# A change to a kernel

A Trainium2 kernel in raw Bass. Each change is traced through the code before it is run; then its result is given, and at the end why.

## The inputs

From the reference program:

~~~python
D_MODEL = 1024
BATCH = 1
SEQ = 256
DEPTH = 2
N_A = DEPTH // 2
N_B = DEPTH - N_A
CONV_W = 3
N_HEADS = 8
HEAD_DIM = D_MODEL // N_HEADS
BLOCK = 256
TOPK = 3
Q_CHUNK = 32
ROT_DIM = HEAD_DIM // 4
ROPE_THETA = 500000.0
MEM_LEN = 256
MEM_HEADS = 4
MEM_HEAD_DIM = D_MODEL // MEM_HEADS
D_FF = ((8 * D_MODEL + 3 * 256 - 1) // (3 * 256)) * 256
EPS = 1e-6
DEPTH_2 = 1
DN_HEADS = 8
DN_HEAD_DIM = 128
DN_WIDTH = DN_HEADS * DN_HEAD_DIM
CONV_K = 5
CHUNK = 64
MLA_HEADS = 8
Q_LORA = 512
KV_LORA = 256
NOPE_DIM = 128
ROPE_DIM = 64
V_DIM = 128
QK_DIM = NOPE_DIM + ROPE_DIM
MLA_WIDTH = MLA_HEADS * V_DIM
ROPE_THETA_2 = 10000.0
Q_BLOCK = 128
N_EXPERTS = 16
CAPACITY_FACTOR = 2
D_EXPERT = 1024
N_BRANCHES = 2
N_MOD = 6
IN_SPLITS = (3 * DN_WIDTH,
             DN_WIDTH,
             2 * DN_HEADS,
             2 * DN_HEADS,
             Q_LORA,
             KV_LORA,
             ROPE_DIM,
             N_BRANCHES * D_MODEL)
N_IN = sum(IN_SPLITS)
def setup_inputs(seed=0):
    out = dict(first_inputs(seed))
    for name, value in second_inputs(seed + 1).items():
        if name != "x":
            out[name + "_2"] = value
    return out
def setup_inputs(seed=0):
    import zlib
    import numpy as np
    out = dict(_drawn_inputs(seed))
    spreads = {}
    factors = {'norm_mem': 8.0,
     'norm_memkv': 8.0,
     'norm_ffn': 3.278,
     'norm_final': 2.714,
     'kv_norm': 8.0,
     'b_mod_2': 4.165,
     'g_mix_2': 5.612,
     'a_log_2': 2.745,
     'dn_o_gain_2': 8.0,
     'q_gain_2': 8.0,
     'w_uq_2': 3.131,
     'kv_gain_2': 8.0,
     'g_ffn_2': 5.005}
    for name, (base, spread) in spreads.items():
        noise = np.random.default_rng([zlib.crc32(name.encode()), seed]).standard_normal(out[name].shape)
        drawn = base * np.exp(spread * noise) if base else spread * noise
        out[name] = __import__('jax').numpy.asarray(drawn.astype(out[name].dtype))
    for name, factor in factors.items():
        out[name] = (out[name] * factor).astype(out[name].dtype)
    return out
~~~

## The kernel

This version passes the check below. Parts that the changes do not touch are left out, as marked.

~~~python
import math
import concourse.bass as bass
import numpy as np
from concourse import mybir
ALU = mybir.AluOpType
ACT = mybir.ActivationFunctionType
F32 = mybir.dt.float32
F32R = mybir.dt.float32r
I32 = mybir.dt.int32
AX_X = mybir.AxisListType.X
P = 128
EPS = 1e-6
RING = 4
LANDED = 2 * 16
AHEAD = 2
CHUNK_W = 2048
BANK = 512
SEQ = 256
D = 1024
KT = D // P
TT = SEQ // P
D_FF = 2816
FT = D_FF // P
ROT = 32
# ... lines 25 to 40 left out
        self.sem, self.n, self.ops = sem, 0, []
        self.chain, self.links = chain, 0
    def do(self, fn, *after):
        self.n += 1
        def run(e):
            for sem, value in after:
                e.wait_ge(sem, value)
            fn(e).then_inc(self.sem, 1)
        self.ops.append(run)
        return (self.sem, self.n)
# ... lines 51 to 54 left out
        self.e, self.sem, self.base, self.k = e, sem, base, 0
# ... lines 56 to 59 left out
    def link_but_one(self, ins, last=False):
# ... lines 61 to 64 left out
def build(nc, A, out):
    sbuf_at = {}
    top = [0]
    def place(name, shape, dt, offset=None):
        size = 4 * int(np.prod(shape[1:]))
        if offset is None:
            offset = top[0]
            top[0] += (size + 31) // 32 * 32
        sbuf_at[name] = offset
        return nc.alloc_sbuf_tensor_at(name, list(shape), dt, offset=BASE + offset)
    BASE = (nc.sbuf_base + 63) // 64 * 64
    S = {n: nc.alloc_semaphore(n) for n in (
        "pe_done", "act_done", "dve_done", "pool_done", "sp_done",
        "pe_chain", "act_chain", "dve_chain", "pool_chain",
        "hi_ready", "lo_ready", "chunk_used", "act_evac", "dve_evac")}
# ... lines 80 to 85 left out
    bank = [nc.alloc_psum_tensor(f"bank{b}", [P, BANK], F32) for b in range(8)]
    G = bank[:4]
    X = bank[4:]
# ... lines 89 to 91 left out
    side = [place(f"w_mod{s}", [P, 2, D], F32) for s in range(RING)]
    x = place("x", [P, TT, D], F32)
    h_hi = place("h_hi", [P, KT, SEQ], F32R)
    h_lo = place("h_lo", [P, KT, SEQ], F32R)
    xn = place("xn", [P, TT, D], F32)
# ... lines 97 to 102 left out
    swap1 = place("swap1", [ROT, ROT], F32)
    swap2 = place("swap2", [ROPE_2, ROPE_2], F32)
    rope1 = place("rope1", [ROT, 2, SEQ], F32)
    rope2 = place("rope2", [ROPE_2, 2, SEQ], F32)
    a_hi = place("a_hi", [P, FT, SEQ], F32R)
    a_lo = place("a_lo", [P, FT, SEQ], F32R)
    invf = place("invf", [ROPE_2, 2], F32)
    F0 = top[0]
    class Stream:
        n = 0
# ... lines 113 to 118 stand in the diff
    def act_evacs():
# ... lines 120 to 125 stand in the diff
        def store(e):
            for w in waits:
# ... lines 128 to 131 left out
        with nc.Block() as block:
            for engine, queue in ((block.tensor, pe), (block.scalar, act), (block.vector, dve),
                                  (block.gpsimd, pool), (block.sync, sp)):
                def run(e, queue=queue):
                    for op in queue.ops:
# ... lines 137 to 143 stand in the diff
                    body(i * RING + u, u)
        else:
            full = 0
        for c in range(full * RING, n):
            body(c, c % RING)
# ... lines 149 to 151 left out
        (dst, src), = parts
# ... lines 153 to 157 left out
    def load_chunks(n, source, base):
        def run(e):
            def one(c, u):
                slot = (base + u) % RING
                m = base + c
                e.wait_ge(S["chunk_used"], m + 1)
                for dst, src in halves(source(c, raw[slot])):
                    e.dma_start(dst, src).then_inc(raw_in[slot], 16)
            loop(e, n, one)
        sp.raw(run)
    def hi_split(e, m, slot):
        e.wait_ge(raw_in[slot], (m - slot) * (LANDED // RING) + LANDED)
        e.wait_ge(S["chunk_used"], m + 1)
        w = width_of(m)
        e.activation(whi[slot][:, 0:w], raw[slot][:, 0:w], ACT.Copy).then_inc(S["hi_ready"], 1)
    def lo_split(e, m, slot):
        e.wait_ge(S["hi_ready"], m + 1)
        e.wait_ge(S["chunk_used"], m + 1)
# ... lines 176 to 178 left out
    def first_splits():
        for m in range(AHEAD):
# ... lines 181 to 210 stand in the diff
            if isinstance(c, int) and c + AHEAD >= n + follow:
                return
            split(e, m, (base + u + AHEAD) % RING)
        def runner(split, chunk, waits, sem, evbase, links, chain):
            def run(e):
                def one(c, u):
                    splits(e, c, u, split)
                    if chunk is not None:
                        if isinstance(c, int) and c == 0:
                            for s_, v_ in waits:
# ... lines 221 to 229 stand in the diff
            return run
        act.raw(runner(hi_split, act_chunk, act_ready, S["act_evac"], ea, act_links,
# ... lines 232 to 241 left out
    tiles_of = {}
    def wait_tile(e, k):
        if st.tiles is not None and (k == 0 or st.tiles[k] != st.tiles[k - 1]):
            e.wait_ge(*st.tiles[k])
    def cols(W, width=256, first=0):
        K = W.shape[0]
        v = W.rearrange("(k p) n -> p k n", p=P)
        k = K // P
        def source(c, slot):
            return [(slot[:, 0:k * width].rearrange("p (k n) -> p k n", k=k),
                     v[:, :, bass.ds(c * width + first, width)])]
        return source
    def fm_chunk(bh, bl, width=256, kts=KT):
        def chunk(e, c, u, slot):
            for f in range(width // P):
                dst = G[u][:, f * SEQ:(f + 1) * SEQ]
                for k in range(kts):
                    if f == 0:
                        wait_tile(e, k)
                    lo, hi_ = k * width + f * P, k * width + (f + 1) * P
                    e.matmul(dst, whi[slot][:, lo:hi_], bh[:, k, :], start=(k == 0), stop=False)
                    e.matmul(dst, whi[slot][:, lo:hi_], bl[:, k, :], start=False, stop=False)
                    ins = e.matmul(dst, wlo[slot][:, lo:hi_], bh[:, k, :], start=False,
                                   stop=(k == kts - 1))
            return ins
        return chunk
    def tm_chunk(bh, bl, width=256, kts=KT):
        def chunk(e, c, u, slot):
            for t in range(TT):
                dst = G[u][:, t * width:(t + 1) * width]
                for k in range(kts):
                    if t == 0:
                        wait_tile(e, k)
                    xs = slice(t * P, (t + 1) * P)
                    w0, w1 = whi[slot][:, k * width:(k + 1) * width], wlo[slot][:, k * width:(k + 1) * width]
                    e.matmul(dst, bh[:, k, xs], w0, start=(k == 0), stop=False)
                    e.matmul(dst, bh[:, k, xs], w1, start=False, stop=False)
                    ins = e.matmul(dst, bl[:, k, xs], w0, start=False, stop=(k == kts - 1))
            return ins
        return chunk
# ... lines 282 to 290 stand in the diff
            d = dst[:, :, bass.ds(c * width, width)]
            return e.tensor_tensor(d, d, G[u][:, :].rearrange("p (t n) -> p t n", t=TT), ALU.add)
# ... lines 293 to 297 left out
    for n_, k_ in VROWS:
# ... lines 299 to 302 left out
    def col(name, k=0):
        return vcol[:, vat[name] + k:vat[name] + k + 1]
    misc = nc.alloc_semaphore("vectors_in")
    x_in = nc.alloc_semaphore("x_in")
    pos_in = nc.alloc_semaphore("positions_in")
# ... lines 308 to 310 left out
    def load_x(e):
        e.dma_start(x[:, :, :], A["x"][0].rearrange("(t p) d -> p t d", p=P)).then_inc(x_in, 16)
    act.raw(load_x)
    def load_vectors(e):
        for n_, k_ in VROWS:
# ... lines 316 to 335 left out
    for sw, n_ in ((swap1, ROT), (swap2, ROPE_2)):
# ... lines 337 to 344 left out
    for n_ in range(4):
        act.raw(lambda e, n_=n_: e.activation(small[:, 160 + n_:161 + n_], neg_half[:, 0:1], ACT.Copy).then_inc(S["act_evac"], 1))
        act.raw(lambda e, n_=n_: e.activation(small[:, 164 + n_:165 + n_], neg_half[:, 0:1], ACT.Copy).then_inc(S["chunk_used"], 1))
        dve.raw(lambda e, n_=n_: e.memset(small[:, 168 + n_:169 + n_], 0.0).then_inc(S["dve_evac"], 1))
        dve.raw(lambda e, n_=n_: e.memset(small[:, 172 + n_:173 + n_], 0.0).then_inc(S["lo_ready"], 1))
    xfree = {0: None, 1: None, 2: None, 3: None}
# ... lines 351 to 357 stand in the diff
        a_ = dve.do(lambda e: e.tensor_tensor_reduce(
# ... lines 359 to 370 stand in the diff
    def turn_rows(src, ready):
        toks = []
        for j in range(KT // 2):
            w = list(ready) + [t_id] + ([xfree[j]] if xfree[j] else [])
            for kk in range(2):
                for t_ in range(TT):
                    k = 2 * j + kk
                    tp = pe.do(lambda e, j=j, kk=kk, k=k, t_=t_: e.transpose(
                        X[j][:, kk * SEQ + t_ * P:kk * SEQ + (t_ + 1) * P],
                        src[:, t_, k * P:(k + 1) * P], ident[:, :]), *w)
# ... lines 381 to 398 stand in the diff
                continue
            xt = ht_f[:, j % 2, :, :]
            war = [tls[2 * j - 4]] if j >= 2 else []
            for kk in range(2):
                k = 2 * j + kk
                te = dve.do(lambda e, j=j, kk=kk, k=k, xt=xt: e.tensor_scalar(
                    xt[:, kk, :], X[j][:, kk * SEQ:(kk + 1) * SEQ], gain(k), bias(k), ALU.mult, ALU.add), tp, *also, *war)
            xfree[j] = te
            th = act.do(lambda e, j=j, xt=xt: e.activation(h_hi[:, 2 * j:2 * j + 2, :], xt, ACT.Copy), te, *free)
            tl = dve.do(lambda e, j=j, xt=xt: e.tensor_tensor(
                h_lo[:, 2 * j:2 * j + 2, :], xt, h_hi[:, 2 * j:2 * j + 2, :].bitcast(F32), ALU.subtract), th)
            tls += [tl, tl]
        tiles_of[tls[-1]] = tls
        return tls[-1]
# ... lines 413 to 421 stand in the diff
            b = h % 2
            w = list(ready) + ([xfree[b]] if xfree[b] else []) + ([t_soft[h - 2]] if h >= 2 else [])
            tok = None
            for t_ in range(TT):
                tok = pe.do(lambda e, h=h, t_=t_, b=b: score(e, h, t_, X[b][:, t_ * SEQ:(t_ + 1) * SEQ]), *w)
# ... lines 427 to 487 left out
        ts = scores(0)
        tp = softmax(0, ts)
# ... lines 490 to 495 stand in the diff
            tl = values(h, tc)
            tls += [tl] * kts
        tiles_of[tl] = tls
        xfree[0] = xfree[1] = t_soft[heads - 1]
        return tl
    xn_rope = place("xn_rope", [P, KT, SEQ], F32, offset=sbuf_at["xn"])
    qT = place("qT", [P, KT, SEQ], F32, offset=F0)
    kT = place("kT", [P, KT, SEQ], F32, offset=F0 + 8192)
    vv = place("vv", [P, TT, D], F32, offset=F0 + 16384)
    mem = place("mem", [P, TT, D], F32, offset=F0 + 24640)
    pb0 = place("pb0", [P, TT, SEQ], F32, offset=F0 + 32832)
    pb1 = place("pb1", [P, TT, SEQ], F32, offset=F0 + 34880)
    ptb = place("ptb", [P, 2, SEQ], F32, offset=F0 + 38976)
    ht_f = place("ht_f", [P, 2, 2, SEQ], F32, offset=F0 + 38976)
    bc_flat = place("bc_flat", [P, 2 * KT * SEQ], F32, offset=F0)
# ... lines 511 to 514 left out
    causal = place("causal", [P, TT, SEQ], F32, offset=F0 + 36928)
    silu_g = place("silu_g", [P, 2, SEQ], F32, offset=F0)
    prod_g = place("prod_g", [P, 2, SEQ], F32, offset=F0 + 2048)
    KEEP = F0 + 43072
    MW = D // 4
    cw = place("cw", [P, KT, 64], F32, offset=F0 + 41024)
    csil = place("csil", [P, KT], F32, offset=KEEP + 256)
    mrow = place("mrow", [P, MW], F32, offset=KEEP + 288)
    bcol = place("bcol", [P, 48], F32, offset=KEEP + 1312)
# ... lines 524 to 555 stand in the diff
        e.dma_start(mem[:, :, :], A["mem"][0].rearrange("(t p) d -> p t d", p=P)).then_inc(mem_in, 16)
    act.raw(load_mem)
    t = pool.do(lambda e: e.memset(causal[:, :, :], 0.0))
    for t_ in range(TT):
# ... lines 560 to 562 left out
    t_causal = t
    turned = turn_rows(xn, norm_rows(x, [(x_in, 16)]))
# ... lines 565 to 571 left out
    th = split_features(turned, lambda k: col("norm_mix", k), None, [t_vcol])
    t = act.do(lambda e: e.activation(csil[:, :], vcol[:, vat["c_2"]:vat["c_2"] + KT], ACT.Silu), t_vcol)
    t_cw = dve.do(lambda e: e.tensor_copy(cw[:, :, 32:33], csil[:, :].rearrange("p (k a) -> p k a", a=1)), t, t_cw0)
# ... lines 575 to 585 left out
            t = pool.do(lambda e, s_=shift: e.tensor_scalar(ang[:, 3, :], ang[:, 2, :], s_ * TWO_PI, 3.1415925, ALU.add, ALU.min), t)
            t = pool.do(lambda e, j=j, q=q: e.tensor_scalar(ang[:, 4 + 2 * j + q, :], ang[:, 3, :], -3.1415925, None, ALU.max), t)
# ... lines 588 to 600 stand in the diff
        ch.link(e.tensor_tensor(z2, G[u][:, :].rearrange("p (k t) -> p k t", k=2), cT[:, k0:k0 + 2, :], ALU.mult))
        for w in range(CONV1):
            for k in (k0, k0 + 1):
# ... lines 604 to 607 left out
                else:
                    ins = e.scalar_tensor_tensor(out=y, in0=zT[:, k, w:w + SEQ], scalar=wc, in1=y,
                                                 op0=ALU.mult, op1=ALU.add)
                ch.link_but_one(ins, last=(w, k) == (CONV1 - 1, k0 + 1))
        y2 = cT[:, k0:k0 + 2, :]
# ... lines 613 to 641 stand in the diff
            return [(dst[:, :, h, :], W[:, :, h, bass.ds(c * P, P)]) for h in range(2)]
        ta = act_evacs()
        def act_silu(e, c, u, ch):
            e.wait_ge(S["dve_evac"], ev0 + c - 1)
            return e.activation(silu_g[:, u % 2, :], G[u][:, 0:SEQ], ACT.Silu)
        ea0, ev0 = st.evac_a, st.evac_v
        def dve_gate(e, c, u, ch):
            e.wait_ge(S["act_evac"], ea0 + c + 1)
# ... lines 650 to 654 left out
        gemm(FT, source, fm_chunk(h_hi, h_lo), act_chunk=act_silu, dve_chunk=dve_gate, dve_links=2,
             ready=[tx], act_ready=[tx], dve_ready=[tx])
        Wd = A["ffn_w_down"][l].rearrange("(c k p) n -> p c k n", p=P, k=2)
# ... lines 658 to 677 stand in the diff
                        xh, xl = a_hi[:, k, t_ * P:(t_ + 1) * P], a_lo[:, k, t_ * P:(t_ + 1) * P]
# ... lines 679 to 696 stand in the diff
                chunk(e, c, c % RING, (base + c) % RING).then_inc(S["chunk_used"], 1)
# ... lines 698 to 704 stand in the diff
        st.n += n
    def rope_fm(buf, tiles, tab, swap, rows, ready, tmp):
        n = (tiles + 1) // 2
        f = buf[0:rows, :, :].rearrange("p k t -> p (k t)")
        tf = tmp[0:rows, :, :].rearrange("p k t -> p (k t)")
        for j in range(n):
            kk = min(2, tiles - 2 * j)
            w = list(ready) + ([xfree[j % 4]] if xfree[j % 4] else [])
            cs = slice(j * BANK, j * BANK + kk * SEQ)
            tp = pe.do(lambda e, j=j, cs=cs, kk=kk: e.matmul(X[j % 4][0:rows, 0:kk * SEQ], swap[:, :], f[:, cs],
                                                             start=True, stop=True), *w, t_swap)
            td = dve.do(lambda e, j=j, cs=cs, kk=kk: e.tensor_tensor(
                tf[:, cs].rearrange("p (k t) -> p k t", k=kk),
                X[j % 4][0:rows, 0:kk * SEQ].rearrange("p (k t) -> p k t", k=kk),
                tab[:, 1:2, :].broadcast_to((rows, kk, SEQ)), ALU.mult), tp, t_rope, *ready)
            xfree[j % 4] = td
# ... lines 721 to 742 stand in the diff
    gt = place("gt", [P, 2, D], F32, offset=F0)
# ... lines 744 to 750 left out
    gt_in, gfin_in = nc.alloc_semaphore("gt_in"), nc.alloc_semaphore("gfin_in")
    def load_late(e):
        for w in mem_done:
            e.wait_ge(*w)
        for j, v_ in enumerate((2, 5)):
            e.dma_start(gtb[:, j, :], A["b_mod_2"][:, v_ * D:(v_ + 1) * D].broadcast_to((P, D))).then_inc(gt_in, 16)
        e.dma_start(gfin[:, :], A["norm_final"].rearrange("(a d) -> a d", a=1).broadcast_to((P, D))).then_inc(gfin_in, 16)
# ... lines 758 to 764 stand in the diff
            cs = slice(32 * c, 32 * c + 32)
            t1 = dve.do(lambda e, c=c, cs=cs: e.tensor_copy(mexp[cs, c * MW:(c + 1) * MW], mrow[cs, :]), t0, row)
# ... lines 767 to 772 stand in the diff
            src = X[0][:, 0:2 * P].rearrange("p (h c v) -> p c h v", h=2, c=4)[:, :, :, v_]
# ... lines 774 to 780 left out
        xfree[0] = t
        tcol = t
        for j in range(2):
            for hf in range(2):
                b = 1 + hf
                hs = slice(hf * BANK, (hf + 1) * BANK)
                tp = pe.do(lambda e, j=j, b=b, hs=hs: e.matmul(X[b][:, :], sel[:, j, :], mexp[:, hs], start=True, stop=True),
                           t1, t2, xfree[b])
# ... lines 789 to 797 stand in the diff
            op0=ALU.mult, op1=ALU.mult), t, (gfin_in, 48))
    turned = turn_rows(xn, norm_rows(x, [t_x0]))
    th = split_features(turned, lambda k: mcol[:, 1, k:k + 1], lambda k: mcol[:, 0, k:k + 1], [all_used()], also=[tcol])
# ... lines 801 to 809 left out
    gemm(3, cols(Win, first=C_CQ), fm_chunk(h_hi, h_lo), act_chunk=copy_fm(lat[:, :, :]), ready=[th], act_ready=[th])
    def kr_source(c, slot):
        v = Win.rearrange("(k p) n -> p k n", p=P)
        dst = slot[:, 0:KT * 96].rearrange("p (k n) -> p k n", k=KT)
# ... lines 814 to 820 left out
        for t_ in range(TT):
# ... lines 822 to 832 left out
    gemm(1, kr_source, kr_chunk, act_chunk=kr_evac, width=KT * 96)
# ... lines 834 to 841 left out
        t2 = dve.do(lambda e, j=j, n_=(k1 - k0) * P: e.tensor_scalar(rl[:, j, :], X[j][:, 0:SEQ], 1.0 / n_, EPS, ALU.mult, ALU.add), tp, th)
        xfree[j] = t2
# ... lines 844 to 883 left out
        for t_ in range(TT):
# ... lines 885 to 900 left out
        xfree[b] = act_evacs()
    t1 = rope_fm(qr, 8, rope2, swap2, ROPE_2, [act_evacs()], xn_rope)
    t1 = rope_fm(krr, 1, rope2, swap2, ROPE_2, [act_evacs(), t1], xn_rope)
# ... lines 904 to 906 left out
    to = attention(8, 1, 192 ** -0.5, score2, vm, (pb0, pb1), ptb, [act_evacs(), t1], free=[all_used()])
# ... lines 908 to 912 left out
    gemm(4, cols(Win, first=C_G + D), tm_chunk(h_hi, h_lo), act_chunk=sig_tm(gat, ACT.Sigmoid), act_ready=[to], ready=[])
# ... lines 914 to 955 left out
        pool.do(lambda e, b=b, cs=cs: e.memset(blk[cs, cs], 1.0), t)
        pool.do(lambda e, b=b, cs=cs: e.memset(hal[cs, b, :], 1.0), t)
        t2 = pool.do(lambda e, b=b, cs=cs: e.memset(tri[cs, :, cs], 1.0), t)
        pool.do(lambda e, cs=cs: e.affine_select(out=id64[cs, :], in_=id64[cs, :], compare_op=ALU.not_equal,
                                                 fill=1.0, base=0, pattern=[[-1, CH]], channel_multiplier=1), t2)
        pool.do(lambda e, cs=cs: e.affine_select(out=tri[cs, 0, cs], in_=tri[cs, 0, cs], compare_op=ALU.is_ge,
                                                 fill=0.0, base=0, pattern=[[1, CH]], channel_multiplier=-1), t2)
        pool.do(lambda e, cs=cs: e.affine_select(out=tri[cs, 1, cs], in_=tri[cs, 1, cs], compare_op=ALU.is_ge,
                                                 fill=0.0, base=0, pattern=[[-1, CH]], channel_multiplier=1), t2)
# ... lines 965 to 987 left out
    t1 = dve.do(lambda e: e.tensor_scalar(s2, s1, -1.0, None, ALU.mult), t)
    t1 = dve.do(lambda e: e.tensor_tensor(s2, s2, s1, ALU.min), t1)
    t1 = act.do(lambda e: e.activation(s2, s2, ACT.Exp), t1)
    t2 = act.do(lambda e: e.activation(dtb[:, 0, :], dtb[:, 0, :], ACT.Exp), (gfin_in, 48))
    t1 = act.do(lambda e: e.activation(s2, s2, ACT.Ln, bias=1.0), t1)
    t1 = dve.do(lambda e: e.scalar_tensor_tensor(out=s1, in0=s1, scalar=0.0, in1=s2, op0=ALU.max, op1=ALU.add), t1, t)
    t1 = dve.do(lambda e: e.scalar_tensor_tensor(out=gg, in0=s1, scalar=-1.0, in1=dtb[:, 0:1, :].broadcast_to((P, TT, 16)),
                                                 op0=ALU.mult, op1=ALU.mult), t1, t2)
    for t_ in range(TT):
# ... lines 997 to 1002 left out
        tp = pe.do(lambda e, b=b: e.matmul(X[0][:, 64 + 32 * b:96 + 32 * b], hal[:, b, :], ggf, start=True, stop=True))
    v3 = lambda a_: a_.rearrange("p (t s) -> p t s", t=TT)
    t1 = dve.do(lambda e: e.tensor_copy(gc, v3(X[0][:, 0:32])), tp)
    t2 = dve.do(lambda e: e.tensor_tensor(s1, v3(X[0][:, 32:64]), gc, ALU.subtract), t1)
# ... lines 1007 to 1021 left out
    for grp in range(2):
# ... lines 1023 to 1029 left out
        def silu_of(e, c, fin=fin, ev0=ev0):
            e.wait_ge(S["dve_evac"], ev0 + c + 1)
            return e.activation(fin[c // 2][:, (c % 2) * 2:(c % 2) * 2 + 2, :], cy[:, c % 2, :, :], ACT.Silu)
        def act_pad(e, c, u, ch, silu_of=silu_of, ev0=ev0):
            if c not in (0, 4, 5):
                silu_of(e, c - 1)
            e.wait_ge(S["dve_evac"], ev0 + max(0, c - 1))
            return e.activation(pad[:, c % 2, :, 2:2 + SEQ], G[u][:, :].rearrange("p (k t) -> p k t", k=2), ACT.Copy)
        def dve_conv(e, c, u, ch, h0=h0, ea0=ea0):
            e.wait_ge(S["act_evac"], ea0 + c + 1)
# ... lines 1040 to 1049 left out
        tz = None
        for b in range(2):
            for o_ in (0, SEQ + 2):
                tz = dve.do(lambda e, b=b, o_=o_: e.memset(pad[:, b, :, o_:o_ + 2], 0.0), *group_free)
# ... lines 1054 to 1063 stand in the diff
        for j in range(4):
            src = (qf, kf)[j // 2][:, (j % 2) * 2:(j % 2) * 2 + 2, :]
# ... lines 1066 to 1352 left out
        def chunk(e, c, u, ch):
            e.wait_ge(S["dve_evac"], ev0 + c - 1)
            cs = slice(c * 256, (c + 1) * 256)
            ch.link(e.tensor_tensor(mt[:, c % 2, :, :], G[u][:, :].rearrange("p (t n) -> p t n", t=TT),
                                    gt[:, gate:gate + 1, cs].broadcast_to((P, TT, 256)), ALU.mult))
            return e.tensor_tensor(x[:, :, cs], x[:, :, cs], mt[:, c % 2, :, :], ALU.add)
# ... lines 1359 to 1363 left out
    E, C = N_EXP, CAP
# ... lines 1365 to 1367 left out
    SG = place("SG", [P, TT, E * C], F32, offset=A0 + 4096)
    GT = place("GT", [P, E // 4, SEQ], F32, offset=A0 + 8192)
# ... lines 1370 to 1453 left out
    XG, XD, XT = X[0:2], X[2], X[3]
# ... lines 1455 to 1483 left out
        def chunk(name, x_, j, dst, lhs):
            n_ = chunk_at[name, x_, j]
            e.wait_ge(e_in[n_ % NSLOT], 16 * (n_ // NSLOT + 1))
            for kk in range(2):
                for c in range(4):
                    ins = e.matmul(dst[32 * c:32 * c + 32, :], lhs(2 * j + kk),
                                   wexp[n_ % NSLOT][:, kk, c * W4:(c + 1) * W4],
                                   start=(j == 0 and kk == 0), stop=(j == 3 and kk == 1))
            ins.then_inc(e_used, 1)
# ... lines 1493 to 1498 left out
        def down(x_):
            e.wait_ge(e_hT, x_ + 1)
            if x_:
                e.wait_ge(e_yea, x_)
                e.wait_ge(e_yev, x_)
            else:
                e.wait_ge(e_gates, 2)
            for j in range(4):
                chunk("w_down_2", x_, j, XD[:, 0:W4], lambda k: hT[x_ % 2][:, k % 2, (k // 2) * C:(k // 2 + 1) * C])
# ... lines 1508 to 1632 left out
~~~

## The check

Each version is built for the chip and then run in the instruction-level simulator with its race detector on. The run must end, and the outputs must be finite and agree with the reference within bounds. A version can fail by a data race, a semaphore race, a deadlock, NaN or inf, wrong values, a read of memory that it has not written, or a refusal by the build. The simulator fills memory that was never written with NaN and refuses most reads of bytes that still belong to an earlier tile.

## Change 1, to the kernel above

~~~diff
--- before.py
+++ after.py
@@ -113,6 +113,7 @@
         evac_a = 4
         evac_v = 4
         tiles = None
+        bank = 0
     st = Stream()
     def all_used():
         return (S["chunk_used"], RING + st.n)
@@ -120,6 +121,7 @@
         return (S["act_evac"], st.evac_a)
     def dve_evacs():
         return (S["dve_evac"], st.evac_v)
+    bank_free = [[] for _ in range(4)]
     def finish():
         stored = nc.alloc_semaphore("stored")
         waits = [all_used(), dve_evacs(), act_evacs(), (S["dve_done"], dve.n), (S["pool_done"], pool.n)]
@@ -137,7 +139,7 @@
                         op(e)
                 engine(run)
     def loop(e, n, body):
-        full = n // RING
+        full = max(0, n) // RING
         if full >= 2:
             with e.Fori(0, full) as i:
                 for u in range(RING):
@@ -181,30 +183,39 @@
             act.raw(lambda e, m=m: hi_split(e, m, m % RING))
             dve.raw(lambda e, m=m: lo_split(e, m, m % RING))
     def gemm(n, source, pe_chunk, act_chunk=None, dve_chunk=None, ready=(), act_ready=(),
-             dve_ready=(), follow=AHEAD, act_links=0, dve_links=0, banks_of=None, width=CHUNK_W):
+             dve_ready=(), follow=AHEAD, act_links=0, dve_links=0, banks_of=None, width=CHUNK_W,
+             bank0=None):
         base = st.n
         ea, ev = st.evac_a, st.evac_v
         load_chunks(n, source, base)
         narrow.update({base + c: width for c in range(n) if width < CHUNK_W})
         tiles = [tiles_of[r] for r in ready if r in tiles_of]
+        b0 = st.bank if bank0 is None else bank0
+        st.bank = (b0 + n) % RING
+        by_dve = dve_chunk is not None and banks_of != "act"
+        evac, e0 = (S["dve_evac"], ev) if by_dve else (S["act_evac"], ea)
+        free = [list(bank_free[(b0 + c) % RING]) for c in range(RING)]
+        for c in range(max(0, n - RING), n):
+            bank_free[(b0 + c) % RING] = [(evac, e0 + c + 1)]
         def run_pe(e):
             for sem, value in ready:
                 if (sem, value) not in tiles_of:
                     e.wait_ge(sem, value)
-            e.wait_ge(S["act_evac"], ea)
-            if banks_of != "act":
-                e.wait_ge(S["dve_evac"], ev)
             def one(c, u):
                 slot = (base + u) % RING
-                st.tiles = tiles[0] if tiles and u == 0 else None
+                first = isinstance(c, int) and c == 0
+                st.tiles = tiles[0] if tiles and first else None
                 e.wait_ge(S["hi_ready"], base + c + 1)
                 e.wait_ge(S["lo_ready"], RING + base + c + 1)
-                if dve_chunk is not None and banks_of != "act":
-                    e.wait_ge(S["dve_evac"], ev + c - 3)
+                if isinstance(c, int) and c < RING:
+                    for w in free[c]:
+                        e.wait_ge(*w)
                 else:
-                    e.wait_ge(S["act_evac"], ea + c - 3)
-                pe_chunk(e, c, u, slot).then_inc(S["chunk_used"], 1)
-            loop(e, n, one)
+                    e.wait_ge(evac, e0 + c - 3)
+                pe_chunk(e, c, (u + b0) % RING, slot).then_inc(S["chunk_used"], 1)
+            for c in range(min(n, RING)):
+                one(c, c)
+            loop(e, n - RING, lambda c, u: one(c + RING, u))
         pe.raw(run_pe)
         def splits(e, c, u, split):
             m = base + c + AHEAD
@@ -221,9 +232,9 @@
                                 e.wait_ge(s_, v_)
                         e.wait_ge(S["chunk_used"], RING + base + c + 1)
                         ch = Chain(e, chain[0], chain[1] + c * links)
-                        chunk(e, c, u, ch).then_inc(sem, 1)
+                        chunk(e, c, (u + b0) % RING, ch).then_inc(sem, 1)
                         assert ch.k == links, (ch.k, links)
-                if chunk is not None:
+                if chunk is not None and n >= 2 * RING:
                     for s_, v_ in waits:
                         e.wait_ge(s_, v_)
                 loop(e, n, one)
@@ -282,9 +293,9 @@
     def copy_fm(dst):
         flat = dst.rearrange("p k t -> p (k t)")
         return lambda e, c, u, ch: e.activation(flat[:, bass.ds(c * BANK, BANK)], G[u][:, :], ACT.Copy)
-    def copy_tm(dst, width=256):
+    def copy_tm(dst, width=256, first=0):
         return lambda e, c, u, ch: e.activation(
-            dst[:, :, bass.ds(c * width, width)],
+            dst[:, :, bass.ds(first + c * width, width)],
             G[u][:, 0:TT * width].rearrange("p (t n) -> p t n", t=TT), ACT.Copy)
     def add_tm(dst, width=256):
         def chunk(e, c, u, ch):
@@ -351,7 +362,7 @@
     def w5col(w, k):
         return vcol[:, 128 + w * 24 + k:129 + w * 24 + k]
     slot_of = {"n": 0}
-    def rstd_rows(src, ready, width):
+    def rstd_rows(src, ready, width, half=None):
         s0 = (slot_of["n"] % 8) * 8
         slot_of["n"] += 1
         ss, rs = small[:, s0:s0 + 2], small[:, s0 + 2:s0 + 4]
@@ -359,12 +370,12 @@
             out=xn[:, 0, 0:width], in0=src[:, 0, :], in1=src[:, 0, :], scale=1.0, scalar=0.0,
             op0=ALU.mult, op1=ALU.add, accum_out=ss[:, 0:1]), *ready)
         b_ = act.do(lambda e: e.activation(xn[:, 1, 0:width], src[:, 1, :], ACT.Square,
-                                           accum_out=ss[:, 1:2]), *ready)
+                                           accum_out=ss[:, 1:2]), *(half or ready))
         t = dve.do(lambda e: e.tensor_scalar(rs, ss, 1.0 / width, EPS, ALU.mult, ALU.add), a_, b_)
         t = pool.do(lambda e: e.tensor_tensor(ss, rs, neg_half[:, 0:2], ALU.pow), t, t_nh)
         return ss, t
-    def norm_rows(src, ready):
-        rs, t = rstd_rows(src, ready, D)
+    def norm_rows(src, ready, half=None):
+        rs, t = rstd_rows(src, ready, D, half)
         t0 = dve.do(lambda e: e.tensor_scalar(xn[:, 0, :], src[:, 0, :], rs[:, 0:1], None, ALU.mult), t)
         t1 = act.do(lambda e: e.activation(xn[:, 1, :], src[:, 1, :], ACT.Copy, scale=rs[:, 1:2]), t)
         return [t0, t1]
@@ -381,18 +392,19 @@
                     w = []
             toks.append(tp)
         return toks
-    def split_features(toks, gain, bias, free, also=()):
+    def split_features(toks, gain, bias, free, also=(), into=None):
         tls = []
+        to_hi, to_lo = into or (h_hi, h_lo)
         for j in range(KT // 2):
             tp = toks[j]
             if bias is None:
                 pair = [(2 * j + kk, X[j][:, kk * SEQ:(kk + 1) * SEQ]) for kk in range(2)]
                 for k, xj in pair:
-                    th = act.do(lambda e, k=k, xj=xj: e.activation(h_hi[:, k, :], xj, ACT.Copy, scale=gain(k)),
+                    th = act.do(lambda e, k=k, xj=xj: e.activation(to_hi[:, k, :], xj, ACT.Copy, scale=gain(k)),
                                 tp, *free)
                 for k, xj in pair:
                     tl = dve.do(lambda e, k=k, xj=xj: e.scalar_tensor_tensor(
-                        out=h_lo[:, k, :], in0=xj, scalar=gain(k), in1=h_hi[:, k, :].bitcast(F32),
+                        out=to_lo[:, k, :], in0=xj, scalar=gain(k), in1=to_hi[:, k, :].bitcast(F32),
                         op0=ALU.mult, op1=ALU.subtract), th)
                 xfree[j] = tl
                 tls += [tl, tl]
@@ -413,9 +425,10 @@
     def norm_to_features(src, ready, gain, bias, free, vector=None):
         rows = norm_rows(src, ready)
         if vector is not None:
-            modulate(vector)
+            for j in range(4):
+                modulate(vector, j)
         return split_features(turn_rows(xn, rows), gain, bias, free)
-    def attention(heads, kts, scale, score, v, pbuf, ptbuf, ready, causal=None, free=(), dh=None):
+    def attention(heads, kts, scale, score, v, pbuf, ptbuf, ready, causal=None, free=(), vector=None):
         t_soft, t_pt, t_pv = {}, {}, {}
         sc0 = 64
         def scores(h):
@@ -490,6 +503,8 @@
         for h in range(heads):
             if h + 1 < heads:
                 ts = scores(h + 1)
+            if vector is not None and h < 4:
+                modulate(vector, h)
             tc = turn(h, tp)
             if h + 1 < heads:
                 tp = softmax(h + 1, ts)
@@ -524,32 +539,34 @@
     mod_used = nc.alloc_semaphore("mod_used")
     side_in = [nc.alloc_semaphore(f"mod_in{s}") for s in range(RING)]
     t_cw0 = pool.do(lambda e: e.memset(cw[:, :, :], 0.0))
-    def modulate(v_):
+    MOD_ORDER = (1, 2, 3, 0, 4, 5)
+    def modulate(v_, j):
+        n_ = MOD_ORDER.index(v_)
         def load(e):
-            for j in range(4):
-                if v_:
-                    e.wait_ge(mod_used, 4 * (v_ - 1) + j + 1)
-                e.dma_start(side[j][:, :, :], A["w_mod_2"][0].rearrange("(k p) n -> p k n", p=P)
-                            [:, 2 * j:2 * j + 2, v_ * D:(v_ + 1) * D]).then_inc(side_in[j], 16)
+            if n_:
+                e.wait_ge(mod_used, 4 * (n_ - 1) + j + 1)
+            e.dma_start(side[j][:, :, :], A["w_mod_2"][0].rearrange("(k p) n -> p k n", p=P)
+                        [:, 2 * j:2 * j + 2, v_ * D:(v_ + 1) * D]).then_inc(side_in[j], 16)
         sp.raw(load)
-        free = xfree[3]
+        free = list(bank_free[3]) + [t_cw] if j == 0 else []
         def run_pe(e):
-            e.wait_ge(*t_cw)
-            e.wait_ge(*free)
-            for j in range(4):
-                e.wait_ge(side_in[j], 16 * (v_ + 1))
-                for kk in range(2):
-                    for c in range(4):
-                        ins = e.matmul(X[3][32 * c:32 * c + 32, 0:MW], cw[:, 2 * j + kk, 32 - v_:64 - v_],
-                                       side[j][:, kk, c * MW:(c + 1) * MW], start=(j == 0 and kk == 0), stop=(j == 3 and kk == 1))
-                ins.then_inc(mod_used, 1)
+            for w in free:
+                e.wait_ge(*w)
+            e.wait_ge(side_in[j], 16 * (n_ + 1))
+            for kk in range(2):
+                for c in range(4):
+                    ins = e.matmul(G[3][32 * c:32 * c + 32, 0:MW], cw[:, 2 * j + kk, 32 - v_:64 - v_],
+                                   side[j][:, kk, c * MW:(c + 1) * MW], start=(j == 0 and kk == 0), stop=(j == 3 and kk == 1))
+            ins.then_inc(mod_used, 1)
         pe.raw(run_pe)
-        done = (mod_used, 4 * v_ + 4)
-        if v_ == 0:
-            xfree[3] = dve.do(lambda e: e.tensor_copy(mrow[:, :], X[3][:, 0:MW]), done)
-        else:
-            xfree[3] = dve.do(lambda e: e.tensor_tensor(mrow[:, :], mrow[:, :], X[3][:, 0:MW], ALU.add), done, t_mod["row"])
-        t_mod["row"] = xfree[3]
+        if j == 3:
+            done = (mod_used, 4 * n_ + 4)
+            if n_ == 0:
+                t = dve.do(lambda e: e.tensor_copy(mrow[:, :], G[3][:, 0:MW]), done)
+            else:
+                t = dve.do(lambda e: e.tensor_tensor(mrow[:, :], mrow[:, :], G[3][:, 0:MW], ALU.add), done, t_mod["row"])
+            bank_free[3] = [t]
+            t_mod["row"] = t
     t_mod = {}
     mem_in = nc.alloc_semaphore("mem_in")
     def load_mem(e):
@@ -588,13 +605,15 @@
     t_ang = t
     t_z0 = pool.do(lambda e: e.memset(zT[:, :, 0:CONV1 - 1], 0.0))
     W = A["conv_w_in"][0]
-    gemm(8, cols(W), fm_chunk(h_hi, h_lo), act_chunk=lambda e, c, u, ch: e.activation(
-        bc_flat[:, bass.ds(c * BANK, BANK)], G[u][:, :], ACT.Copy), ready=[th])
+    def copy_bc(first):
+        return lambda e, c, u, ch: e.activation(bc_flat[:, (first + c) * BANK:(first + c + 1) * BANK], G[u][:, :], ACT.Copy)
+    gemm(4, cols(W), fm_chunk(h_hi, h_lo), act_chunk=copy_bc(0), ready=[th])
+    mem_rows = norm_rows(mem, [(mem_in, 16), th])
+    gemm(4, cols(W, first=D), fm_chunk(h_hi, h_lo), act_chunk=copy_bc(4))
     t_bc = act_evacs()
     for j, (tab, n_) in enumerate(((rope1, ROT), (rope2, ROPE_2))):
         for q in range(2):
             t_rope = act.do(lambda e, j=j, q=q, tab=tab, n_=n_: e.activation(tab[:, q, :], ang[0:n_, 4 + 2 * j + q, :], ACT.Sin), t_ang)
-    mem_rows = norm_rows(mem, [(mem_in, 16), th])
     def conv_chunk(e, c, u, ch):
         k0 = 2 * c
         z2 = zT[:, k0:k0 + 2, CONV1 - 1:PADZ]
@@ -613,29 +632,35 @@
         ch.link(e.tensor_tensor(y2, y2, bT[:, k0:k0 + 2, :], ALU.mult))
         ch.link(e.tensor_copy(a_hi[:, k0:k0 + 2, :], y2))
         return e.tensor_tensor(a_lo[:, k0:k0 + 2, :], y2, a_hi[:, k0:k0 + 2, :].bitcast(F32), ALU.subtract)
+    h2 = (a_hi[:, 8:16, :], a_lo[:, 8:16, :])
+    keys2 = [place("keys2a", [P, 6, SEQ], F32, offset=sbuf_at["a_lo"] + 16 * SEQ * 4),
+             place("keys2b", [P, 2, SEQ], F32, offset=sbuf_at["a_hi"] + 16 * SEQ * 4)]
+    t_memkv = split_features(turn_rows(xn, mem_rows), lambda k: col("norm_memkv", k), None, [t_rope], into=h2)
     ev0 = st.evac_v
     gemm(4, cols(W, first=2 * D), fm_chunk(h_hi, h_lo), dve_chunk=conv_chunk, dve_links=9,
          dve_ready=[t_bc, t_z0, t_rope])
     t_conv_out = dve_evacs()
     tiles_of[t_conv_out] = [(S["dve_evac"], ev0 + k // 2 + 1) for k in range(KT)]
-    t_memkv = split_features(turn_rows(xn, mem_rows), lambda k: col("norm_memkv", k), None, [all_used()])
-    modulate(0)
+    gemm(4, cols(A["mem_w_kv"][0]), fm_chunk(*h2), act_chunk=copy_fm(kT), ready=[t_memkv], act_ready=[t_conv_out])
     gemm(4, cols(A["conv_w_out"][0]), tm_chunk(a_hi, a_lo), dve_chunk=add_tm(x), ready=[t_conv_out])
-    def mem_attention(l, x_ready, tm_):
+    def mem_attention(l, features, into, key, vector):
         W = A["mem_w_kv"][l]
-        gemm(4, cols(W), fm_chunk(h_hi, h_lo), act_chunk=copy_fm(kT), ready=[tm_],
-             act_ready=[x_ready])
-        gemm(4, cols(W, first=D), tm_chunk(h_hi, h_lo), act_chunk=copy_tm(vv))
-        tx = norm_to_features(x, [x_ready], lambda k: col("norm_mem", 8 * l + k), None, [all_used()], vector=1 + 3 * l)
-        gemm(4, cols(A["mem_w_q"][l]), fm_chunk(h_hi, h_lo), act_chunk=copy_fm(qT), ready=[tx])
+        x_ready = dve_evacs()
+        rows = norm_rows(x, [x_ready])
+        gemm(2, cols(W, first=D), tm_chunk(*features), act_chunk=copy_tm(vv), act_ready=[x_ready])
+        tx = split_features(turn_rows(xn, rows), lambda k: col("norm_mem", 8 * l + k), None, [all_used()], into=into)
+        gemm(2, cols(W, first=D + 512), tm_chunk(*features), act_chunk=copy_tm(vv, first=512))
+        gemm(4, cols(A["mem_w_q"][l]), fm_chunk(*into), act_chunk=copy_fm(qT), ready=[tx], act_ready=[tx])
         def score(e, h, t_, dst):
             for k in (2 * h, 2 * h + 1):
-                ins = e.matmul(dst, qT[:, k, t_ * P:(t_ + 1) * P], kT[:, k, :], start=(k == 2 * h), stop=(k == 2 * h + 1))
+                ins = e.matmul(dst, qT[:, k, t_ * P:(t_ + 1) * P], key(k), start=(k == 2 * h), stop=(k == 2 * h + 1))
             return ins
-        to = attention(4, 2, 256 ** -0.5, score, vv, (pb0, pb1), ptb, [act_evacs(), dve_evacs()], free=[all_used()])
+        to = attention(4, 2, 256 ** -0.5, score, vv, (pb0, pb1), ptb, [act_evacs(), dve_evacs()], free=[all_used()],
+                       vector=vector)
         gemm(4, cols(A["mem_w_o"][l]), tm_chunk(a_hi, a_lo), dve_chunk=add_tm(x), ready=[to])
-    def ffn(l, last=False, between=None):
-        tx = norm_to_features(x, [dve_evacs()], lambda k: col("norm_ffn", 8 * l + k), None, [all_used()], vector=2 + 3 * l)
+    def ffn(l, prepare=None, between=None):
+        tx = norm_to_features(x, [dve_evacs()], lambda k: col("norm_ffn", 8 * l + k), None, [all_used()], vector=(2, 5)[l])
+        prepared = prepare() if prepare else None
         W = A["ffn_w_gu"][l].rearrange("(k p) (h n) -> p k h n", p=P, h=2)
         def source(c, slot):
             dst = slot[:, :].rearrange("p (k h n) -> p k h n", k=KT, h=2)
@@ -658,20 +683,37 @@
         def down_source(c, slot):
             return [(slot[:, :].rearrange("p (k n) -> p k n", k=2), Wd[:, bass.ds(c, 1), :, :].rearrange("p a k n -> p (a k) n"))]
         n = FT // 2
-        extra = between([tx, all_used()]) if between else None
-        down(n, down_source, last)
-        for t_ in range(TT):
-            for hf in range(2):
-                b = 2 * t_ + hf
-                xs = x[:, t_, hf * BANK:(hf + 1) * BANK]
-                tok = dve.do(lambda e, b=b, xs=xs: e.tensor_tensor(xs, xs, G[b][:, :], ALU.add), all_used())
-        return (tok, extra) if between else tok
-    def down(n, source, last):
+        extra = between(prepared) if between else None
+        done = down(n, down_source)
+        for b in DOWN_BANKS:
+            t_, hf = b // 2, b % 2
+            xs = x[:, t_, hf * BANK:(hf + 1) * BANK]
+            tok = dve.do(lambda e, b=b, xs=xs: e.tensor_tensor(xs, xs, G[b][:, :], ALU.add), done[b])
+            bank_free[b] = [tok]
+            if b == 3:
+                half = [tok]
+        return tok, half, extra
+    DOWN_BANKS = (2, 3, 0, 1)
+    down_bank = nc.alloc_semaphore("down_bank")
+    down_n = {"n": 0}
+    def down(n, source):
+        n0 = down_n["n"]
+        down_n["n"] += 4
+        free = [list(w) for w in bank_free]
+        all_gated = dve_evacs()
         def chunk(e, c, u, slot):
-            for kk in range(2):
+            if c == 1:
+                e.wait_ge(*all_gated)
+            last = c == n - 1
+            for kb in ([(kk, b) for b in DOWN_BANKS for kk in range(2)] if last else
+                       [(kk, b) for kk in range(2) for b in DOWN_BANKS]):
+                kk, b = kb
+                if c == 0 and kk == 0:
+                    for w in free[b]:
+                        e.wait_ge(*w)
                 k = 2 * c + kk
-                for t_ in range(TT):
-                    for hf in range(2):
+                for t_ in (b // 2,):
+                    for hf in (b % 2,):
                         dst = G[2 * t_ + hf][:, :]
                         w0 = whi[slot][:, kk * D + hf * BANK:kk * D + (hf + 1) * BANK]
                         w1 = wlo[slot][:, kk * D + hf * BANK:kk * D + (hf + 1) * BANK]
@@ -679,18 +721,17 @@
                         e.matmul(dst, xh, w0, start=(k == 0), stop=False)
                         e.matmul(dst, xh, w1, start=False, stop=False)
                         ins = e.matmul(dst, xl, w0, start=False, stop=(k == 2 * n - 1))
+                if last and kk == 1 and b != DOWN_BANKS[-1]:
+                    ins.then_inc(down_bank, 1)
             return ins
+        gemm_straight(n, source, chunk)
+        done = {b: (down_bank, 3 * (n0 // 4) + i + 1) for i, b in enumerate(DOWN_BANKS[:3])}
+        done[DOWN_BANKS[3]] = all_used()
+        return done
+    def gemm_straight(n, source, chunk):
         base = st.n
-        gemm_straight(n, source, chunk, last=last)
-    def gemm_straight(n, source, chunk, ready=(), last=False):
-        base = st.n
-        ea, ev = st.evac_a, st.evac_v
         load_chunks(n, source, base)
         def run_pe(e):
-            for sem, value in ready:
-                e.wait_ge(sem, value)
-            e.wait_ge(S["act_evac"], ea)
-            e.wait_ge(S["dve_evac"], ev)
             for c in range(n):
                 e.wait_ge(S["hi_ready"], base + c + 1)
                 e.wait_ge(S["lo_ready"], RING + base + c + 1)
@@ -698,7 +739,7 @@
         pe.raw(run_pe)
         def ahead(split):
             def run(e):
-                loop(e, n - AHEAD * last, lambda c, u: split(e, base + c + AHEAD, (base + u + AHEAD) % RING))
+                loop(e, n, lambda c, u: split(e, base + c + AHEAD, (base + u + AHEAD) % RING))
             return run
         act.raw(ahead(hi_split))
         dve.raw(ahead(lo_split))
@@ -721,22 +762,30 @@
         b3 = buf[0:rows, 0:tiles, :]
         t = dve.do(lambda e: e.tensor_tensor(b3, b3, tab[:, 0:1, :].broadcast_to((rows, tiles, SEQ)), ALU.mult), td, tp)
         return dve.do(lambda e: e.tensor_tensor(b3, b3, tmp[0:rows, 0:tiles, :], ALU.add), t)
-    mem_attention(0, dve_evacs(), t_memkv)
-    tx = ffn(0)
-    th = norm_to_features(x, [tx], lambda k: col("kv_norm", k), None, [all_used()], vector=3)
-    gemm(4, cols(A["w_kv"]), fm_chunk(h_hi, h_lo), act_chunk=copy_fm(kT), ready=[th])
-    t1 = rope_fm(kT, KT, rope1, swap1, ROT, [act_evacs(), th], xn_rope)
+    mem_attention(0, h2, (h_hi, h_lo), lambda k: kT[:, k, :], 1)
+    tx, tx1, _ = ffn(0)
+    rows = norm_rows(x, [tx], tx1)
+    for j in range(4):
+        modulate(3, j)
+    turned = turn_rows(xn, rows)
+    th = split_features(turned, lambda k: col("kv_norm", k), None, [all_used()])
+    th2 = split_features(turned, lambda k: col("norm_mix", 8 + k), None, [all_used()], into=h2)
+    gemm(4, cols(A["w_kv"]), fm_chunk(h_hi, h_lo), act_chunk=copy_fm(kT), ready=[th], act_ready=[th2])
+    t1 = rope_fm(kT, KT, rope1, swap1, ROT, [act_evacs(), th2], xn_rope)
+    rows = norm_rows(mem, [(mem_in, 16), t1])
     gemm(4, cols(A["w_kv"], first=D), tm_chunk(h_hi, h_lo), act_chunk=copy_tm(vv))
-    th = norm_to_features(x, [tx, t1], lambda k: col("norm_mix", 8 + k), None, [all_used()])
-    gemm(4, cols(A["moba_w_q"][0]), fm_chunk(h_hi, h_lo), act_chunk=copy_fm(qT), ready=[th])
-    t1 = rope_fm(qT, KT, rope1, swap1, ROT, [act_evacs(), t1, th], xn_rope)
-    t_memkv = norm_to_features(mem, [(mem_in, 16), t1], lambda k: col("norm_memkv", 8 + k), None, [all_used()])
+    t_memkv = split_features(turn_rows(xn, rows), lambda k: col("norm_memkv", 8 + k), None, [all_used()])
+    gemm(4, cols(A["moba_w_q"][0]), fm_chunk(*h2), act_chunk=copy_fm(qT), ready=[th2], act_ready=[t_memkv])
+    t1 = rope_fm(qT, KT, rope1, swap1, ROT, [act_evacs(), t_memkv], xn_rope)
+    t_q = act_evacs()
+    gemm(4, cols(A["mem_w_kv"][1]), fm_chunk(h_hi, h_lo), act_chunk=lambda e, c, u, ch: e.activation(
+        keys2[c // 3][:, 2 * c % 6:2 * c % 6 + 2, :], G[u][:, :].rearrange("p (k t) -> p k t", k=2), ACT.Copy), ready=[t_memkv])
     def score1(e, h, t_, dst):
         return e.matmul(dst, qT[:, h, t_ * P:(t_ + 1) * P], kT[:, h, :], start=True, stop=True)
-    to = attention(8, 1, 128 ** -0.5, score1, vv, (pb0, pb1), ptb, [act_evacs(), t1, t_causal],
-                   causal=causal, free=[all_used()])
+    to = attention(8, 1, 128 ** -0.5, score1, vv, (pb0, pb1), ptb, [t_q, t1, t_causal],
+                   causal=causal, free=[all_used()], vector=0)
     gemm(4, cols(A["moba_w_o"][0]), tm_chunk(a_hi, a_lo), dve_chunk=add_tm(x), ready=[to])
-    mem_attention(1, dve_evacs(), t_memkv)
+    mem_attention(1, (h_hi, h_lo), h2, lambda k: keys2[k // 6][:, k % 6, :], 4)
     A0 = sbuf_at["a_hi"]
     XN = sbuf_at["xn"]
     mem_done = [all_used(), dve_evacs(), act_evacs()]
@@ -758,7 +807,8 @@
         for j, nm in enumerate(("a_log_2", "dt_bias_2")):
             e.dma_start(dtb[:, j, :], A[nm].rearrange("a b c -> a (b c)").broadcast_to((P, 16))).then_inc(gfin_in, 16)
     act.raw(load_late)
-    def modulation_rows(after):
+    def modulation_prepare():
+        after = [all_used(), dve_evacs()]
         row = t_mod["row"]
         t0 = dve.do(lambda e: e.memset(mexp[:, :], 0.0), *after)
         for c in range(4):
@@ -767,6 +817,9 @@
         t = dve.do(lambda e: e.tensor_reduce(srow[:, :], ident[:, :].rearrange("p (c v) -> p v c", c=4), AX_X, ALU.add), t_id, *after)
         for j, v_ in enumerate((2, 5)):
             t2 = dve.do(lambda e, j=j, v_=v_: e.tensor_scalar(sel[:, j, :], ones[:, :], srow[:, v_:v_ + 1], None, ALU.mult), t)
+        return row, t1, t2
+    def modulation_rows(prepared):
+        row, t1, t2 = prepared
         for h in range(2):
             tp = pe.do(lambda e, h=h: e.transpose(X[0][:, h * P:(h + 1) * P], mrow[:, h * P:(h + 1) * P], ident[:, :]), row, xfree[0])
         for j, (v_, gain) in enumerate(((0, None), (1, "g_mix_2"), (3, None), (4, "g_ffn_2"))):
@@ -789,9 +842,9 @@
                 xfree[b] = dve.do(lambda e, j=j, b=b, hs=hs: e.tensor_tensor(
                     gt[:, j, hs], gtb[:, j, hs], X[b][:, :], ALU.add), tp, (gt_in, 32))
         return tcol
-    tx, tcol = ffn(1, between=modulation_rows)
+    tx, tx1, tcol = ffn(1, modulation_prepare, modulation_rows)
     C_Z, C_B, C_CQ, C_CKV, C_KR, C_G = 3072, 4096, 4128, 4640, 4896, 4960
-    rs, t = rstd_rows(x, [tx], D)
+    rs, t = rstd_rows(x, [tx], D, tx1)
     for t_ in range(TT):
         t_x0 = dve.do(lambda e, t_=t_, rs=rs: e.scalar_tensor_tensor(
             out=x[:, t_, :], in0=x[:, t_, :], scalar=rs[:, t_:t_ + 1], in1=gfin[:, :],
@@ -1054,10 +1107,10 @@
         def conv_chunks(n, first, *free, bank=0, conv_source=conv_source, act_pad=act_pad, dve_conv=dve_conv):
             products = fm_chunk(h_hi, h_lo)
             gemm(n, lambda c, slot: conv_source(first + c, slot),
-                 lambda e, c, u, slot: products(e, c, u + bank, slot),
-                 act_chunk=lambda e, c, u, ch: act_pad(e, first + c, u + bank, ch),
+                 products,
+                 act_chunk=lambda e, c, u, ch: act_pad(e, first + c, u, ch),
                  dve_chunk=lambda e, c, u, ch: dve_conv(e, first + c, u, ch), dve_links=9, banks_of="act",
-                 ready=[*free], act_ready=[*free, tz], dve_ready=[tz])
+                 ready=[*free], act_ready=[*free, tz], dve_ready=[tz], bank0=bank)
         conv_chunks(4, 0, *group_free)
         t_qk = act.do(lambda e, silu_of=silu_of: silu_of(e, 3))
         squares, lengths = [], []
~~~

### Trace

1. The hunks in order.
 - `Stream.bank` and `bank_free`: a rotating start bank and per-bank release tokens for G[0..3].
 - `loop`: guards a negative n.
 - `gemm`: drops the two global evacuation waits on PE, peels four chunks, waits per bank, adds `b0`/`bank0`. The queue-head `waits` now apply only for n >= 8.
 - `copy_tm(first)`; `half` in `rstd_rows`/`norm_rows`; `into` in `split_features`.
 - `attention(vector)`; `modulate(v_, j)` moves from X[3] to G[3], with `MOD_ORDER`.
 - Conv projection split 4+4; `h2`, `keys2a`, `keys2b` alias a_hi/a_lo.
 - `mem_attention`, `ffn` and `down` are reworked, with a `down_bank` semaphore.
 - Main sequence: `th2`, early keys. `modulation_prepare` moves before the gate/up gemm. `conv_chunks` passes `bank0`.

2. PE loop by hand, gate/up, n = 22. Chunks 0..3 wait on `free[c]`. The loop then runs n-4 = 18: full = 4, so c+4 covers 4..19 and the tail gives 20, 21 with u = 0, 1. Bank is (u+b0)%4, and ACT and DVE use the same expression. Chunk 4 waits e0+1, which is chunk 0's evacuation; chunk 21 waits e0+18, which is chunk 17's. Then `bank_free` records chunks 18..21 as e0+19..e0+22. For n = 1, 2, 3 the negative loop count gives no trips. Counts agree.

3. Do the evacuation engines lose their ready waits? For n < 8, `full` is 0, so c is a Python int and c == 0 waits inside `one`, after that chunk's split. For n = 22 the head wait remains. Closed.

4. Does dropping the PE evacuation waits expose operands? A gemm with empty `ready`, such as the vv products, reads features that an earlier PE gemm already waited for. Later gemms name tokens such as `tx`, `th`, `th2`, `t_memkv`, `t_conv_out` or `to`. `wait_tile` runs on chunk 0's first f or t over all k, so every tile is covered.

5. `down` chunk 0 reads a_hi tiles 0 and 1 before `all_gated`, which comes at c == 1. Bank 2's free token is at least e0+19, far past the gates for those tiles. Closed by `for w in free[b]`. In the last chunk, banks 2, 3, 0 increment `down_bank` three times per call (1..3, then 4..6). Bank 1 uses `all_used()`, read after `st.n += n`. `half` is bank 3's DVE token, after bank 2's, so both halves of x[:, 1, :] are finished. The ACT square reads only that row group.

6. Modulation: order 1, 2, 3, 0, 4, 5 matches the calls mem 0, ffn 0, kv, moba, mem 1, ffn 1. Vector n_ loads slot j after `mod_used` reaches 4(n_-1)+j+1, and `side_in` is 16(n_+1). Is G[3] still unread at j = 0? `list(bank_free[3])` holds the last evacuation. No gemm is queued between j = 0 and j = 3, and the DVE add becomes the next token. SP cannot deadlock, since each load waits only for matmuls of an earlier vector, queued earlier on PE.

7. Aliases. a_hi and a_lo have 22 tiles: h2 is 8..15, keys2a is a_lo 16..21, keys2b is a_hi 16..17. Attention output is eight tiles (4x2 or 8x1), 0..7 through `tls += [tl] * kts`. Key chunks c = 0..3 go to columns 0, 2, 4 of keys2a and 0 of keys2b; `key(k)` reads k//6, k%6. The keys are written before the moba attention, and the next a_hi tiles 16 and up are written by ffn(1) gating, behind `tx`. No tile is read before its writer.

8. kT overlaps the upper half of `bc_flat` (F0+8192 to F0+16384). The early key gemm has `act_ready=[t_conv_out]`, so conv reads finish first. `copy_bc` slices use integer c with n = 4. Moving `norm_rows(mem)` earlier writes xn only after `th`, and `th` follows every transpose of xn. The later norm of x waits for `x_ready`, whose matmuls follow the memory transposes on PE.

9. Two splits now read one set of X banks: `th` into h_hi, then `th2` into h2. Does ACT's second read of X[j] meet DVE's first? The second split's `th` waits `tp` and `all_used()` only, and no DVE token. Both are reads, so the values cannot change logically, but the Trainium skill's PSUM page says reads against reads in one bank and quadrant can collide at the same time. Schedule: ACT must run eight activations (j = 0..3) before returning to X[0]. DVE's two operations for j start after ACT's two for j. At the skill's VectorE table rates, each 256-column PSUM operation is about 357 ns on ACT and 392 ns on DVE. ACT returns to X[0] near 2.86 us, when DVE has left it near 1.50 us. ACT reaches X[1] near 3.57 us; DVE left it near 2.28 us. The banks stay apart by two or more, but by timing rather than a wait. The next writer of X[j] uses `xfree[j]`, the second `tl`, which follows both reads.

10. The rope scratch `xn_rope` is in xn: kT waits `th2` and qT waits `t_memkv`, each after the transposes. mem rows wait `t1`. t_memkv overwrites h_hi behind `all_used()`, counted after both w_kv gemms.

11. `modulation_prepare` memsets `mexp` before gate/up. The offset of `mexp` is in left-out lines, so overlap with silu_g or another live buffer is not decided here. Its DVE position follows the split's `tl` operations, which waited for every xn transpose. `prepared` passes row, t1 and t2, and PE still waits for them. `modulation_rows` writes gt at F0 after all gates in DVE order.

12. `conv_chunks` passes `bank0=bank`, so PE, `act_pad` and the release token use one bank index. `banks_of="act"` selects `act_evac` with ea, matching the G reader `act_pad`.

13. Weighing: bank release, aliases and modulation counts close. The riskiest new access is the unordered ACT and DVE pair of reads of X[j]; it has no conflicting write, is separated by eight ACT operations, and `xfree[j] = tl` protects the next write. The hidden `mexp` offset is the other open point. The forecast is a pass, with a data race or bank conflict as the main alternative.

Verdict before the run: it passes the check (chance of passing: 64 in 100).

### Result

The version failed with a data race.

~~~text
PsumBankConflict: PSUM bank conflict (core 0): Activation READ(bank4) and the earlier DVE READ(bank4) both use PSUM bank 4, partitions 0-31, and nothing orders them: the earlier instruction is DVE instruction #278 and engine Activation is only synchronized with DVE instructions through #275.
Prior Instruction I-15698 : DVE TensorScalarPtr wait:S[act_done]>=65 out=[dt.float32r@h_lo_67_set+256:[[2048, 128], [1, 256]]] in=[dt.float32@bank4_set+256:[[512, 128], [1, 256]], dt.float32@vcol_71_set+65:[[256, 128], [1, 1]], dt.float32@h_hi_66_set+256:[[2048, 128], [1, 256]]] op0=AluOpType.mult reverse0=False op1=AluOpType.subtract reverse1=False apply_transpose=False is_tensor_scalar_addr=False is_scalar_tensor_tensor=True is_tensor_tensor_scan=False negate_second_output=False  update:S[dve_done]++1
Current Instruction I-13668 : ACT Activation wait:S[chunk_used]>=69 out=[dt.float32r@a_hi_79_set+2048:[[5632, 128], [1, 256]]] in=[dt.float32@bank4_set:[[512, 128], [1, 256]], 0, dt.float32@vcol_71_set+8:[[256, 128], [1, 1]], 0] func=ActivationFunctionType.Copy  update:S[act_done]++1
~~~

## Trying a fix

Step 9 named this pair and wrongly let timing separate it: bank4 is X[0], DVE #278 is the first split's `tl`, I-13668 the second split's activation, synchronized only through #275. ACT needs each bank's DVE token; `split_features` mends all four banks and keeps overlap.

~~~diff
--- before.py
+++ after.py
@@ -400,7 +400,8 @@
             if bias is None:
                 pair = [(2 * j + kk, X[j][:, kk * SEQ:(kk + 1) * SEQ]) for kk in range(2)]
+                held = [xfree[j]] if xfree[j] else []
                 for k, xj in pair:
                     th = act.do(lambda e, k=k, xj=xj: e.activation(to_hi[:, k, :], xj, ACT.Copy, scale=gain(k)),
-                                tp, *free)
+                                tp, *free, *held)
                 for k, xj in pair:
                     tl = dve.do(lambda e, k=k, xj=xj: e.scalar_tensor_tensor(
~~~

In the second split `xfree[j]` is the first split's last DVE read of that bank, so ACT now waits for it. In other calls it names work queued earlier, so no cycle of waits arises, and no count or buffer changes. The remaining risk is a second fault that this one hid, chiefly in left-out lines: the place of `mexp`, or a fixed use of a G bank after the PE evacuation waits went. Chance of passing: 70 in 100.

The patched version passed the check.

The run confirms the cause: with `*held`, both ACT copies of a bank wait for the first split's last DVE read of it, and the version passes; it was not run on a chip. That is a real order, so a cure. It gives up only the unordered read pair; other banks may still overlap. Where `turn_rows` already waited on the same `xfree[j]`, the added wait repeats what `tp` implies.

## Why change 1 failed

The rule that decides is the checker's: two engines in one bank and quadrant must be ordered, reads included. The Trainium skill's PSUM page agrees that read against read collides.

The earlier kernel ran a second `norm_to_features`: its transposes waited `xfree[j]`, and ACT then waited `tp`. Sharing `turned` removed that link.

Chip harm is unclear. The page says simultaneous reads raise an error and return wrong data, but ACT's eight copies probably keep the two apart (not run).

The trace in hindsight. Step 9 found the exact pair and went wrong in closing it: "The banks stay apart by two or more, but by timing rather than a wait." It had noted that the second split waits "`tp` and `all_used()` only, and no DVE token", and that read against read can collide. It then assumed that estimated durations count as an order. The check looks for synchronization, so the step's own findings pointed to the failure beforehand.

The estimate itself recounts: eight ACT copies at 357 ns give 2.86 us, against 1.50 us for DVE on `X[0]`. It bears on the chip, not on the check.

Step 13 repeated the error with "it has no conflicting write", which is true but does not help, since the rule cited in step 9 counts reads too. It also cited `xfree[j] = tl`, which in the failing version guarded only the next writer; the patched version also makes ACT's second read wait on the token of the first split's `tl`.

To carry over. When a change lets two engines access the same quadrant of one PSUM bank, even if both only read, look for a chain of semaphore waits that orders the accesses, directly or through a third engine; a gap computed from instruction times orders nothing for the race detector.
